# A change to a kernel

A Trainium2 kernel in raw Bass. Each change is traced through the code before it is run; then its result is given, and at the end why.

## The inputs

From the reference program:

~~~python
D_MODEL = 1024
BATCH = 1
SEQ = 512
DEPTH = 2
GRID_W = 64
CTX_LEN = 256
GROUP_W = D_MODEL // 4
D_MIX = 4 * GROUP_W
NA_HEADS = 4
NA_HD = GROUP_W // NA_HEADS
NA_KH = 8
NA_KW = 16
MLA_HEADS = 4
MLA_NOPE = 64
MLA_ROPE = 32
MLA_V = GROUP_W // MLA_HEADS
MLA_Q_RANK = 256
MLA_KV_RANK = 128
DIFF_HEADS = 4
DIFF_V = GROUP_W // DIFF_HEADS
DIFF_QK = DIFF_V // 2
SSD_D_INNER = GROUP_W
SSD_HD = 64
SSD_HEADS = SSD_D_INNER // SSD_HD
SSD_GROUPS = 2
SSD_STATE = 128
SSD_CONV = 5
SSD_CHUNK = 64
SSD_XBC = SSD_D_INNER + 2 * SSD_GROUPS * SSD_STATE
NA_IN = 3 * NA_HEADS * NA_HD
MLA_IN = MLA_Q_RANK + MLA_KV_RANK + MLA_ROPE
DIFF_IN = 2 * DIFF_HEADS * 2 * DIFF_QK + DIFF_HEADS * DIFF_V
SSD_IN = SSD_D_INNER + SSD_XBC + 2 * SSD_HEADS
N_IN = NA_IN + MLA_IN + DIFF_IN + SSD_IN
SPLIT_AT = [NA_IN, NA_IN + MLA_IN, NA_IN + MLA_IN + DIFF_IN]
ROPE_DIM = 32
ROPE_BASE = 10000.0
Q_BLOCK = 128
MOE_GROUPS = 4
MOE_EPG = 4
MOE_EXPERTS = MOE_GROUPS * MOE_EPG
MOE_TOP_K = 2
~~~

The reference program's inputs, by name, type and shape:

~~~text
x: float32 [1, 512, 1024]
c: float32 [1, 1024]
ctx: float32 [1, 256, 1024]
c_ctx: float32 [1024]
w_mod: float32 [2, 1024, 6144]
b_mod: float32 [2, 6144]
g_mix: float32 [2, 1024]
w_in: float32 [2, 1024, 2984]
w_out: float32 [2, 1024, 1024]
na_g_q: float32 [2, 64]
na_g_k: float32 [2, 64]
na_rel_bias: float32 [2, 4, 15, 31]
mla_g_qa: float32 [2, 256]
mla_w_qb: float32 [2, 256, 384]
mla_g_kva: float32 [2, 128]
mla_w_kvb: float32 [2, 128, 512]
mla_g_q: float32 [2, 96]
mla_g_k: float32 [2, 96]
diff_g_q: float32 [2, 32]
diff_g_k: float32 [2, 32]
diff_lambda: float32 [2, 4, 32]
diff_g_sub: float32 [2, 64]
ssd_conv_w: float32 [2, 5, 768]
ssd_conv_b: float32 [2, 768]
ssd_dt_bias: float32 [2, 2, 4]
ssd_a_log: float32 [2, 2, 4]
ssd_d: float32 [2, 2, 4]
ssd_g_norm: float32 [2, 256]
g_ffn: float32 [2, 1024]
moe_w_group: float32 [2, 1024, 4]
moe_b_group: float32 [2, 4]
moe_w_expert: float32 [2, 1024, 16]
moe_b_expert: float32 [2, 16]
moe_w_gate: float32 [2, 16, 1024, 512]
moe_w_up: float32 [2, 16, 1024, 512]
moe_w_down: float32 [2, 16, 512, 1024]
~~~

## The kernel

This version passes the check below. Parts that the changes do not touch are left out, as marked.

~~~python
from contextlib import ExitStack
import math
import numpy as np
import concourse.bass as bass
from concourse import mybir
ALU = mybir.AluOpType
ACT = mybir.ActivationFunctionType
AX = mybir.AxisListType
F32 = mybir.dt.float32
I32 = mybir.dt.int32
P = 128
D = 1024
# ... lines 13 to 26 left out
DQK = 32
# ... lines 28 to 39 left out
EXP, EPG, GROUPS, FF = 16, 4, 4, 512
# ... lines 41 to 118 left out
    for L in range(LAYERS):
# ... lines 120 to 143 left out
def build(nc, io, out):
    st = ExitStack()
    with st:
        sems = {}
        def S(name):
            if name not in sems:
                sems[name] = st.enter_context(nc.semaphore(name))
            return sems[name]
# ... lines 152 to 154 left out
        X = sb("arena", ARENA)
# ... lines 156 to 212 left out
        def streams(lo, hi):
            r = []
            if lo < CTX:
                r.append((1, lo, CTX))
            r.append((0, max(lo, CTX), hi))
# ... lines 218 to 220 left out
        def segs(lo):
            return [(0, 512), (512, N)] if lo == 0 else [(CTX, N)]
# ... lines 223 to 266 left out
        def grid_cols(v, lo, width):
            return bc(v[:, CTX + lo:CTX + lo + 1], (1, width), (GRID, 8))
# ... lines 269 to 285 left out
        for L in range(LAYERS):
# ... lines 287 to 294 left out
                    O_SLOT[u - 3], O_COL[u - 3], O_ENG[u - 3] = (slot_n - 1, 2 * P, f[-1][3]) if joined else (slot_n, 0, "d")
                    SET[u - 3] = (u - 3) % 2
                    slot_n += 0 if joined else 1
        def shared(u, q):
            return F_SLOT[u, q] in (O_SLOT[u - 1],) if u else False
        def slots_before(L, par):
            last = max(n for u, n in O_SLOT.items() if u < U0[L] + len(UN[L]))
            return (last + 2 - par) // 2
        def last_fill(u):
            return F_SLOT[u, len(fills(u)) - 1]
        def regions(u):
            return [2 * ((2 * u + k) % 3) for k in range(2)]
        def score_cols(u, k):
            b = regions(u)[k]
            w = {True: 512, False: 512 if ALLU[u][0] == "na" else N}[ALLU[u][2] < CT]
            return PS[:, b:b + 2, :].rearrange("p b n -> p (b n)")[:, 0:w]
        def prob(u, k, w=N):
            a = prob_at[(2 * u + k) % 6]
            return ar(a, w)
        PT_AT = [[PNK, PDK], list(PT_B)]
        def probT(u, k):
            a = PT_AT[SET[u]][k]
            return p[:, :, a:a + 256]
        def fill_dst(u, k, c0, nc_):
            if ALLU[u][2] < CT:
                return probT(u, k)[:, 0:CT, :]
            return probT(u, k)[:, c0:c0 + nc_, 0:P]
        def out_parts(u, o):
            g, h, t = ALLU[u]
            if g == "dif":
                return [(od[:, t + x, HD * h:HD * h + HD], o[:, x * HD:(x + 1) * HD], att_cols(2, u, 0)[:, x:x + 1])
                        for x in range(CT if t < CT else 1)]
            v = oT[:, (0 if g == "na" else 2) + h // 2]
            if t < CT:
                return [(v[:, 0:CTX], o[:, 0:CTX], None)]
            if g == "mla":
                return [(v[:, t * P:(t + 1) * P], o[:, 0:P], None)]
            j = t - CT
            return [(grid_cols(v, c0, w), bc(o[:, x:x + 1], (8, w), (1, 8)), None)
                    for c0, w, x in ([(16 * j + 8, 16, 0)] if j < 3 else [(GRID - 8, 8, 0), (0, 8, 64)])]
        def od_evacs(L, par):
            last = max(s for u, s in O_SLOT.items() if u < U0[L] + len(UN[L]) and ALLU[u][0] == "dif")
            return (last + 2 - par) // 2
        def near_blocks(kind, t, v, b):
            if t < CT:
                return [(v[:, 0:2, t * P:(t + 1) * P], PS[:, b, 0:2 * P].rearrange("p (q n) -> p q n", q=2))]
            r0 = 2 * (t - CT)
            return [(bc(v[:, 0, CTX + at + r0:CTX + at + r0 + 1], (N, 2), (1, 2), (8, w)),
                     bc(PS[:, b, c0:c0 + 1], (P, 2), (GRID, 2), (1, w)))
                    for c0, w, at in (((8, GRID - 8, 0), (0, 8, SEQ - 64)) if kind == 3 else ((0, GRID, 0),))]
        def fin_dst(L, f):
            half, i = FIN[L][f]
            c, t = 4 + 2 * half, out_tiles(L)[i]
            return bc(oT[:, c, t * P:t * P + 1], (P, 2), (N, 2), (1, P))
        KT = [[(kind, t) for kind in range(4) for t in (range(NT) if kind % 2 == 0 else out_tiles(L))] for L in range(LAYERS)]
        KT0 = [0, len(KT[0])]
        KTN = [[sum(1 for kind, _ in KT[L] if kind < q) for q in range(5)] for L in range(LAYERS)]
        KT_JOB = [{24 + q: [2 * q, 2 * q + 1] for q in range(6)}, {23 + q: [2 * q, 2 * q + 1] for q in range(5)}]
        KT_JOB[0].update({30 + q: [KTN[0][2] + q] for q in range(NT)})
        KT_JOB[1].update({28 + q: [KTN[1][2] + 3 * q + x for x in range(3)] for q in range(2)})
        NDK_SQ, NDK_SQRT, NDQ_SQ, NDQ_SQRT = [22, 22], [25, 25], [29, 27], [31, 28]
        def kt_evs(L, kind, par):
            return (KT0[L] + KTN[L][kind] + 1 - par) // 2
        FIN = [[(half, i) for half in range(2) for i in range(0, len(out_tiles(L)), 2)] for L in range(LAYERS)]
        FIN0 = [0, len(FIN[0])]
        FIN_AT = [len(UN[L]) - len(UN[L]) // 8 for L in range(LAYERS)]
        SU = []
        for L in range(LAYERS):
            o0, o1 = [0, 1, 2, 3, 4, 5], [1, 0, 5, 4, 3, 2]
            SU += [(L, dd, o[i]) for i in range(NT) for dd, o in ((0, o0), (1, o1))]
        YU = [0]
        for L, dd, t in SU:
            YU.append(YU[-1] + (1 if t in out_tiles(L) else 0))
        ITEMS = [rank_items(L)[0] for L in range(LAYERS)]
        NI = [len(it) for it in ITEMS]
        I0 = [0, NI[0]]
        SUBS = [[(k, q) for k, it in enumerate(ITEMS[L]) for q in range(it[2])] for L in range(LAYERS)]
        NS = [len(x) for x in SUBS]
        G0 = [0, NS[0]]
        def subs_through(L, r):
# ... lines 375 to 381 stand in the diff
            return k + 1 if k >= TAIL_I[L] else k
        def item_par(L, k):
            return ring_i(L, k) % 2
        def parity_items(L, k):
            return sum(1 for l2 in range(L + 1) for j in range(NI[l2]) if item_par(l2, j) == item_par(L, k) and (l2 < L or j < k))
        def stores(L, par, k):
            return 4 * sum(1 for l2 in range(L + 1) for j in range(NI[l2]) if item_par(l2, j) == par and (l2 < L or j < k))
        def slot_loads(n, L, pos):
            return sum(1 for l2 in range(L + 1) for j in range(EXP - 1)
                       if ring_e(l2, j) % n == ring_e(L, pos) % n and (l2 < L or j <= pos))
        def slot_before(n, L, pos):
            r = ring_e(L, pos) - n
            return None if r == TAIL_E[L] else r - 1 if r > TAIL_E[L] else r
        def next_item(L, g):
            k, q = SUBS[L][g]
            n = ITEMS[L][k][2]
            return k + 1 if q == max(n - 2, 0) and k + 1 < NI[L] else None
        OT0 = [0, NT]
        OTN = [NT, NT - CT]
        modrow_at = [(A_F + 8192, A_C + 12288), (A_F + 8128, A_F + 8640), (A_F + 8192, A_F + 8704)]
        silu_c = [ar(A_F + 8704, 32 * DC), ar(A_D + 4096, 32 * DC), ssd[:, 0:32 * DC]]
        def modrow(i):
            return ar(modrow_at[mod_part(i)][i % 2], 512)
        def mod_w(i):
            return ar(MOD_AT[i], 4096)
        rs = ar(A_F + 3264, N)
        wqb = ar(A_D, 768)
        wkvb = ar(A_D + XW, 512)
        sca = A_F + F_KM
        scs = A_F + F_KM + 3328
        nds = A_F + 8 * N
        def cT(t):
            return ar(scs + 384 * (t % 2), 384).rearrange("p (c n) -> p c n", c=3)
        def sq_m(t):
            return ar(scs + 768 + 768 * (t % 2), 768)
        def ncol(L, kind, n=P):
            return cols[0:n, COL_N + 4 * L + kind:COL_N + 4 * L + kind + 1]
        def att_cols(kind, u, k=0, n=4):
            a = 16 * kind + 4 * (u % 4) + (2 * k if ALLU[u][2] < CT else k)
            return att[:, a:a + n]
        def ratio_cols(u, n):
            return att[:, 48 + 2 * (u % 4):48 + 2 * (u % 4) + n]
        sq_dif = ar(A_D + 2048, NT * GW).rearrange("p (t d) -> p t d", t=NT)
        sq_scan = p[:, :, PSQ:PSQ + GW]
        near4 = ar(A_D, HEADS * 2 * NEAR).rearrange("p (h q n) -> p h q n", h=HEADS, q=2)
        wo_at = [A_E + c * D for c in range(3)] + [A_E + 4096 + c * D for c in range(3)] + [A_D, A_D + D]
        def wo(c, m):
            return ar(wo_at[c] + m * P, P)
        def sv(k):
            return ssd[:, k * 48:(k + 1) * 48].rearrange("p (t h) -> p t h", t=NT)
        def GMb(w):
            return ar(sca + 256 * (YU[w] % 2), 256)
        def Mall(w):
            return ar(sca + 512 + 512 * (YU[w] % 2), 512)
        def Mb(w, h):
            return Mall(w)[:, h * P:(h + 1) * P]
        def xdt(w):
            return ar(sca + 1536 + 256 * (w % 2), 256)
        def xdte(w):
            return ar(sca + 2048 + 256 * (w % 2), 256)
        def state(dd):
            return ar(sca + 2560 + 256 * dd, 256)
        ytmp = ar(sca + 3072, 256)
        yacc = ar(A_RAW, NT * GW).rearrange("p (t d) -> p t d", t=NT)
        ftok = ar(A_F, 2 * D).rearrange("p (b n) -> p b n", b=2)
        wr = ar(A_F + 2 * D + N, DC * 32).rearrange("p (k n) -> p k n", k=DC)
        RT = A_F + 4 * D
        def r_(off, n):
            return ar(RT + off, n)
        r_lg = r_(0, 120).rearrange("p (t n) -> p t n", t=NT)
        r_oh = [r_(420, 96).rearrange("p (t e) -> p t e", t=NT), r_(516, 96).rearrange("p (t e) -> p t e", t=NT)]
        r_pre = r_(852, (NT + 1) * EXP).rearrange("p (t e) -> p t e", t=NT + 1)
        lgT = ar(A_F + 2 * D, N)
        oh_row = ar(A_F + 6 * D, TOPK * NT * P).rearrange("p (k t n) -> p k t n", k=TOPK, t=NT)
        oh_blk = ar(A_F + 6 * D + TOPK * NT * P, TOPK * NT * NBMAX).rearrange("p (k t n) -> p k t n", k=TOPK, t=NT)
        r_sel = r_(612, 96).rearrange("p (t e) -> p t e", t=NT)
        def r6(k):
            return r_(168 + 6 * k, 6)
        def xg(par):
            return ar(M_X + par * D, D)
# ... lines 462 to 511 left out
        def _(sp):
# ... lines 513 to 547 left out
            for L in range(LAYERS):
# ... lines 549 to 614 left out
                def load_gate_up(pos):
                    e, r = expert_at(pos), ring_e(L, pos)
                    if pos >= 3:
                        q = slot_before(3, L, pos)
                        if q is None:
                            sp.wait_ge(S("xt_ps"), I0[L] + TAIL_I[L] + 1)
# ... lines 621 to 623 left out
                def load_down(pos):
                    e, r = expert_at(pos), ring_e(L, pos)
                    if pos >= 2:
                        q = slot_before(2, L, pos)
                        if q is None:
                            sp.wait_ge(S("xt_ps"), I0[L] + TAIL_I[L] + 1)
# ... lines 630 to 655 left out
                for pos in range(3, TAIL_E[L]):
                    load_gate_up(pos)
                    load_down(pos - 1)
                load_down(TAIL_E[L] - 1)
                lo, n_tail = tail_range(sp, L)
                with sp.Fori(0, n_tail) as i:
                    o = i + lo
                    e = sp.value_load(blk_e[0:1, bass.ds(i + (RANKED - 1), 1)], min_val=0, max_val=EXP - 1)
                    sp.wait_ge(S("t_pe"), 6 * o + (2 * L + 1))
                    sp.dma_start(gu_w(TAIL_E[L]), wgv[bass.ds(e, 1)].rearrange("e p k n -> p (e k) n")).then_inc(S("t_gu"), 16)
                    sp.wait_ge(S("t_pe"), 6 * o + (2 * L + 2))
                    sp.dma_start(down_w(TAIL_E[L]), wdv[bass.ds(e, 1)].rearrange("e p k n -> p (e k) n")).then_inc(S("t_wd"), 16)
                for pos in range(TAIL_E[L], EXP - 1):
# ... lines 669 to 676 left out
        def _(pe):
# ... lines 678 to 816 left out
            def attention(L):
# ... lines 818 to 820 left out
                def operands(u, k):
# ... lines 822 to 826 left out
                    lo = DQK * (2 * (h % 2) + k)
                    return qTn[lo:lo + DQK, 2 + h // 2], kTn[lo:lo + DQK, 2 + h // 2]
# ... lines 829 to 1077 left out
            def experts(L):
# ... lines 1079 to 1081 left out
                gu_free, wd_free = [subs_through(L, TAIL_E[L] - 3)], subs_through(L, TAIL_E[L] - 2)
                gt = first_sub(L, TAIL_I[L]) if TAIL_I[L] < NI[L] else NS[L]
# ... lines 1084 to 1133 left out
                def run(a, ga, gb):
                    x_transposes(a)
                    for g in range(ga, gb):
                        gate_up(g)
                        k = next_item(L, g)
                        if k is not None and k != TAIL_I[L]:
# ... lines 1140 to 1151 left out
                lo, n_tail = tail_range(pe, L)
                last_ones(gt)
                pe.wait_ge(S("xT_a"), I0[L] + TAIL_I[L])
                pe.wait_ge(S("xT_d"), I0[L] + TAIL_I[L])
                par = TAIL_I[L] % 2
                wg, wu, wd = gate_w(TAIL_E[L]), up_w(TAIL_E[L]), down_w(TAIL_E[L])
                with pe.Fori(0, n_tail) as i:
                    o = i + lo
# ... lines 1160 to 1185 left out
                if gt < NS[L]:
                    run(TAIL_I[L], gt, NS[L])
# ... lines 1188 to 1247 left out
        def _(act):
# ... lines 1249 to 1253 left out
            act.sem_inc(S("t_y"), 1)
# ... lines 1255 to 1470 left out
                    if O_ENG[u] != "a":
                        return
                    g, h, t = ALLU[u]
                    s, o = O_SLOT[u], PS[:, 6 + O_SLOT[u] % 2, O_COL[u]:512]
                    act.wait_ge(S("at_ps"), s + 1)
                    for dst, src, r in out_parts(u, o):
                        ins = act.activation(dst, src, ACT.Copy) if r is None else act.activation(dst, src, ACT.Copy, scale=r)
                    ins.then_inc(S(f"at_ev{s % 2}"), 1)
                for i in range(n + 3):
                    u = u0 + i
                    nf = len(fills(u - 2)) if 0 <= i - 2 < n else 0
                    if long_unit(L, i):
                        for q in range((nf + 1) // 2):
                            fill_evac(u - 2, q)
                        exps(u, 0)
                        for q in range((nf + 1) // 2, nf):
                            fill_evac(u - 2, q)
                        if i >= 3:
                            output(u - 3)
                        exps(u, 1)
                    else:
                        if nf:
                            fill_evac(u - 2, 0)
                        if i < n:
                            exps(u, 0)
                        for q in range(1, nf):
                            fill_evac(u - 2, q)
                        if i >= 3:
                            output(u - 3)
                        if i < n:
                            exps(u, 1)
                    if i == 0:
                        for n_ in range(KTN[L][3], KTN[L][4], 2):
                            key_evac(L, n_)
                    t0 = out_tiles(L)[0]
                    if i == FIN_AT[L]:
                        for par in range(2):
                            act.wait_ge(S(f"at_ev{par}"), od_evacs(L, par))
                        act.wait_ge(S("fin_in"), 2 * L + 1)
                        act.activation(sq_dif[:, t0:], od[:, t0:], ACT.Square).then_inc(S("fin_sq"), 1)
                    if i == FIN_AT[L] + 2:
                        act.wait_ge(S("var_f"), L + 1)
                        act.activation(ss[:, 5 * t0:30], ss[:, 5 * t0:30], ACT.Sqrt).then_inc(S("sqrt_f"), 1)
                for f in range(0, len(FIN[L]), 2):
                    act.wait_ge(S("fin_ps"), FIN0[L] + f + 1)
                    act.activation(fin_dst(L, f), PS[:, f, :].rearrange("p (t c n) -> p t c n", t=2, c=2), ACT.Copy
                                   ).then_inc(S("fin_ev0"), 1)
            def rows_and_route(L):
                n = OTN[L]
                for i in range(n):
                    act.wait_ge(S("ftok_ps"), OT0[L] + i + 1)
                    if cnt2(L, i):
                        act.wait_ge(S(f"f_out{i % 2}"), 16 * cnt2(L, i))
                    act.activation(ftok[:, i % 2, :], PS[:, 2 * (i % 2):2 * (i % 2) + 2, :].rearrange("p b n -> p (b n)"),
                                   ACT.Copy).then_inc(S("ftok_a"), 1)
                    act.wait_ge(S("ftok_a"), OT0[L] + i + 1)
                    t = out_tiles(L)[i]
                    act.dma_start(dram["f_rows"][t * P:(t + 1) * P, :], ftok[:, i % 2, :]).then_inc(S(f"f_out{i % 2}"), 16)
                if L == LAYERS - 1:
                    act.wait_ge(S("ftok_ps"), OT0[L] + OTN[L] + 1)
                    act.activation(gate_row, PS[:, 0:2, :].rearrange("p b n -> p (b n)"), ACT.Copy)
                    act.activation(gate_sub, PS[:, 2, 0:2 * P], ACT.Copy).then_inc(S("gates_ready"), 1)
                act.wait_ge(S("rt_in"), L + 1)
                act.activation(r_(120, 24), r_(120, 24), ACT.Exp)
                act.activation(r6(4), r6(4), ACT.Exp).then_inc(S("rt_exp"), 1)
            def experts(L):
                g0, it = G0[L], ITEMS[L]
                def x_evac(k):
                    n = SUB * it[k][2]
                    act.wait_ge(S("xt_ps"), I0[L] + k + 1)
                    act.activation(xT(item_par(L, k))[:, 0:512].rearrange("p (c n) -> p c n", c=4)[:, :, 0:n],
                                   PS[:, 0, :].rearrange("p (c n) -> p c n", c=4)[:, :, 0:n], ACT.Copy).then_inc(S("xT_a"), 1)
                def gate(g):
                    act.wait_ge(S("gu_ps"), g0 + g + 1)
                    if g >= 2:
                        act.wait_ge(S("h_done"), g0 + g - 1)
                    act.activation(silu_g(g), PS[:, 2 + g % 2, 0:P], ACT.Silu).then_inc(S("silu_done"), 1)
                def y_store(g):
                    k, sub = SUBS[L][g]
                    if L == 0:
# ... lines 1551 to 1556 stand in the diff
                    if sub == n - 1:
                        act.wait_ge(S("y_a"), g0 + g + 1)
                        for q in range(4):
                            act.dma_start(y_item(k)[0:SUB * n, q * 256:(q + 1) * 256].rearrange("(b s) c -> s b c", s=SUB),
                                          ysb(item_par(L, k))[32 * q:32 * q + 32, 0:n * 256].rearrange("s (b c) -> s b c", c=256)
                                          ).then_inc(S(f"y_out{item_par(L, k)}"), 16)
                gt = first_sub(L, TAIL_I[L]) if TAIL_I[L] < NI[L] else NS[L]
                def run(a, ga, gb):
                    x_evac(a)
                    for g in range(ga, gb):
                        gate(g)
                        k = next_item(L, g)
                        if k is not None and k != TAIL_I[L]:
                            x_evac(k)
                        if g > ga + 1:
                            y_store(g - 2)
                run(0, 0, gt)
                lo, n_tail = tail_range(act, L)
                y_store(gt - 2)
                y_store(gt - 1)
                par = TAIL_I[L] % 2
                with act.Fori(0, n_tail) as i:
                    o = i + lo
                    act.wait_ge(S("t_pe"), 6 * o + (2 * L + 3))
                    act.activation(xT(par)[:, 0:512], PS[:, 0, :], ACT.Copy).then_inc(S("t_act"), 1)
                    act.wait_ge(S("t_pe"), 6 * o + (2 * L + 4))
                    act.activation(t_hid, PS[:, 2, :], ACT.Silu).then_inc(S("t_act"), 1)
                    act.wait_ge(S("t_pe"), 6 * o + (2 * L + 7))
                    if L == 0:
                        act.wait_ge(S(f"y_out{par}"), 16 + 16 * stores(L, par, TAIL_I[L]))
                        act.wait_ge(S("t_y"), 16 * o + 1)
                        act.activation(ysb(par)[:, 0:512], PS[:, 5, :], ACT.Copy).then_inc(S("t_act"), 1)
                    else:
                        act.sem_inc(S("t_act"), 1)
                    act.wait_ge(S("t_act"), 3 * o + 3)
                    act.wait_ge(S("t_dve"), 4 * o + 4)
                    act.dma_start(dram["y_rows"].rearrange("(b p) n -> b p n", p=P)[bass.ds(i + NI[L], 1)]
                                  .rearrange("b p n -> p (b n)"), ysb(par)).then_inc(S("t_y"), 16)
                if gt < NS[L]:
                    run(TAIL_I[L], gt, NS[L])
                    y_store(NS[L] - 2)
                    y_store(NS[L] - 1)
                act.wait_ge(S("t_y"), 16 * (n_tail + lo) + 1)
                act.sem_inc(S("y_all"), 1)
            for L in range(LAYERS):
                if L == 0:
                    cond_silu(0)
                    tokens_in()
                else:
                    tile_norm()
                in_proj(L)
                attention(L)
                if L == 0:
                    cond_silu(1)
                    cond_silu(2)
                mid_norm(L)
                rows_and_route(L)
                experts(L)
        @block.vector
        def _(dve):
            link = Chain(dve, S("dve_chain"))
            dve.wait_ge(S("tables_in"), 32)
            mul = ALU.mult
            for t in range(NT):
                dve.wait_ge(S("tok_ps"), t + 1)
                dve.tensor_copy(hT[:, 4:8, t * P:(t + 1) * P],
                                PS[:, 2 * (t % 2) + 1, :].rearrange("p (c n) -> p c n", c=4)).then_inc(S("tok_d"), 1)
            def mod_evac(i):
                dve.wait_ge(S("wmod_used"), 4 * (i + 1))
                if i >= 2:
                    dve.wait_ge(S("modc_ps"), i - 1)
                dve.tensor_copy(modrow(i), PS[:, mod_banks(i)[0] + i % 2, :]).then_inc(S("mod_ev"), 1)
            def mod_sum(i):
                L, n = mod_jobs[i]
                dve.wait_ge(S("modc_ps"), i + 1)
                dve.tensor_reduce(mod4[:, L, 4 * n:4 * n + 4, :],
                                  bc(PS[:, mod_banks(i)[1] + i % 2, 0:1], (P, 4), (1, 2), (32, 4)), AX.X, ALU.add)
            def mod_scale(L, j0, j1, ws):
                if L == 0 and j0 == 0:
                    dve.wait_ge(S("tables_in"), 32)
# ... lines 1637 to 2044 left out
            def route(L):
# ... lines 2046 to 2125 left out
                link(dve.tensor_scalar(base2, base2, float(P), float(P * (NI[L] + 1) - 1), mul, ALU.add))
# ... lines 2127 to 2163 left out
            def experts(L):
# ... lines 2165 to 2178 left out
                def y_gated(g):
                    k, sub = SUBS[L][g]
                    dve.wait_ge(S("dn_ps"), g0 + g + 1)
                    if sub == 0:
                        dve.wait_ge(S(f"y_out{item_par(L, k)}"), 16 + 16 * stores(L, item_par(L, k), k))
                        if k == TAIL_I[L] + 1:
                            dve.wait_ge(S("t_y"), 16 * (n_tail + lo) + 1)
# ... lines 2186 to 2199 left out
                gt = first_sub(L, TAIL_I[L]) if TAIL_I[L] < NI[L] else NS[L]
                def run(a, ga, gb):
                    x_evac(a)
                    for g in range(ga, gb):
                        up(g)
                        k = next_item(L, g)
                        if k is not None and k != TAIL_I[L]:
# ... lines 2207 to 2217 left out
                lo, n_tail = tail_range(dve, L)
                last_ones(gt)
                par = TAIL_I[L] % 2
                with dve.Fori(0, n_tail) as i:
                    o = i + lo
# ... lines 2223 to 2229 left out
                    dve.wait_ge(S(f"y_out{par}"), 16 + 16 * stores(L, par, TAIL_I[L]))
                    dve.wait_ge(S("t_y"), 16 * o + 1)
# ... lines 2232 to 2239 left out
                if gt < NS[L]:
                    run(TAIL_I[L], gt, NS[L])
# ... lines 2242 to 2294 left out
        def _(pool):
            pool.memset(zt[:, :], 0.0).then_inc(S("zeros"), 1)
            for L in range(LAYERS):
# ... lines 2298 to 2312 left out
                def token_rows(k):
                    n = SUB * ITEMS[L][k][2]
                    if k >= 2:
                        pool.wait_ge(S("xt_ps"), I0[L] + (k if TAIL_I[L] <= k <= TAIL_I[L] + 1 else k - 1))
# ... lines 2317 to 2319 left out
                for k in range(TAIL_I[L]):
                    token_rows(k)
                pool.wait_ge(S("xt_ps"), I0[L] + TAIL_I[L] - 1)
                lo, n_tail = tail_range(pool, L)
                with pool.Fori(0, n_tail) as i:
                    o = i + lo
                    pool.wait_ge(S("t_pe"), 6 * o + (2 * L + 1))
                    pool.tensor_copy(slot1[:, 0:1], slots[:, bass.ds(i + NI[L], 1)]).then_inc(S("t_slot"), 1)
                    pool.wait_ge(S("t_slot"), o + 1)
                    pool.nop(nofuse=True)
                    pool.indirect_dma_start(
                        out=xg(TAIL_I[L] % 2), out_offset=None, in_=dram["f_rows"],
                        in_offset=bass.IndirectOffsetOnAxis(ap=slot1[:, 0:1], axis=0)).then_inc(S("t_xg"), 16)
                for k in range(TAIL_I[L], NI[L]):
                    token_rows(k)
                for k in range(2):
                    pool.wait_ge(S(f"y_out{k}"), 16 + 16 * stores(L, k, NI[L]))
# ... lines 2337 to 2381 left out
~~~

## The check

Each version is built for the chip and then run in the instruction-level simulator with its race detector on. The run must end, and the outputs must be finite and agree with the reference within bounds. A version can fail by a data race, a semaphore race, a deadlock, NaN or inf, wrong values, a read of memory that it has not written, or a refusal by the build. The simulator fills memory that was never written with NaN and refuses most reads of bytes that still belong to an earlier tile.

## Change 1, to the kernel above

~~~diff
--- before.py
+++ after.py
@@ -375,7 +375,7 @@
             return G0[L] + sum(1 for k, _ in SUBS[L] if ITEMS[L][k][0] <= r)
         def first_sub(L, k):
             return SUBS[L].index((k, 0))
-        TAIL_E, TAIL_I = [EXP - 1, 12], [NI[0], 12]
+        TAIL_E, TAIL_I = [13, 12], [16, 12]
         def ring_e(L, pos):
             return pos + 1 if pos >= TAIL_E[L] else pos
         def ring_i(L, k):
@@ -1551,6 +1551,8 @@
                         act.wait_ge(S("dn_ps"), g0 + g + 1)
                         if sub == 0:
                             act.wait_ge(S(f"y_out{item_par(L, k)}"), 16 + 16 * stores(L, item_par(L, k), k))
+                            if k == TAIL_I[L] + 1:
+                                act.wait_ge(S("t_y"), 16 * (n_tail + lo) + 1)
                         act.activation(ysb(item_par(L, k))[:, sub * 256:(sub + 1) * 256], PS[:, 5 + g % 2, 0:256], ACT.Copy
                                        ).then_inc(S("y_a"), 1)
                     n = it[k][2]
~~~

### Trace

1. Hunk 1 sets `TAIL_E[0]` from 15 to 13 and `TAIL_I[0]` from `NI[0]` to 16. This moves layer 0's dynamic tail loop between items 15 and 16. It touches ring indices, the slots of `gu_w`, `down_w`, `xg`, `xT` and `ysb`, and every wait written with these constants. Hunk 2 adds a wait on `t_y` in the Scalar engine's `y_store`, under `L == 0`, at `k == TAIL_I[L] + 1`.

2. Can `n_tail` and `lo` be unbound in `y_store`? `run(0, 0, gt)`, `y_store(gt - 2)` and `y_store(gt - 1)` handle k ≤ 15. The new branch needs k = 17, reached only in `run(TAIL_I[L], gt, NS[L])`, after `lo, n_tail = tail_range(act, L)`. Both names are bound by then.

3. Gate/up weight ring in layer 0: positions 0..12 keep rings 0..12, the tail has ring 13, and positions 13 and 14 have rings 14 and 15. Three slots: the tail uses slot 1, last held by ring 10, and `subs_through(L, TAIL_E[L] - 3)` gives rank 10. Position 13 follows ring 11; position 14 follows ring 12. Ring 16, which would follow the tail, is never loaded.

4. Down weights, two slots: the tail's ring 13 follows ring 11, matching `TAIL_E[L] - 2`. Position 13 (ring 14) follows ring 12. Position 14 (ring 15) follows the tail: `slot_before` returns None and SP waits for `xt_ps >= I0 + 17`. The transposes of item 16 come after the tail matmuls on TensorE, whose matmuls complete in program order, so the slot is free.

5. Could SP deadlock? It loads positions 13 and 14 only after its tail loop. Items 0..15 must therefore use ranks up to 12 only, and item 16 must start rank 13. `rank_items` is left out, so this alignment cannot be read. It asks for three extra items over one per rank. Nothing printed contradicts it.

6. Gather buffer `xg`: the tail has ring 16, parity 0. Its previous user is item 14, and the pool waits `xt_ps >= TAIL_I - 1 = 15`. Item 16 has ring 17, parity 1, after item 15: it waits for 16. Item 17 has ring 18, parity 0, after the tail: it waits for 17, so item 16's transposes follow the tail's. Item 18, if present, also waits for 17, which covers item 16. All four distances are right.

7. Output buffer `ysb`: the first tail trip waits `y_out0 >= 16 + 16*stores(0, 0, 16)`. Even items 0..14 number 8, so stores is 32 and the value 528; each item adds four times 16. A middle trip waits `t_y >= 16*o + 1`. Item 16 uses `ysb(1)`, with stores 32 for the odd items. Item 17 uses `ysb(0)`, which the tail DMAs read. Its `y_out0` target is still 528 and says nothing about the tail. The added `16 * (n_tail + lo) + 1` demands all tail stores. With n_tail = 0 it asks for 1, given by `act.sem_inc(S("t_y"), 1)`. Later parity-0 writes follow it on the same engine.

8. Does the Vector engine's tail half of `ysb(0)` race with item 17? The tail DMA is issued after `t_dve >= 4*o + 4`, and the new wait covers that DMA. The write is ordered.

9. PSUM bank 5 after the tail: the Scalar engine reads `PS[:, 5, :]` in layer 0, unlike layer 1. Could TensorE's down product for item 16 overwrite it? That product needs the hidden values from `gate(gt)`. The Scalar engine runs `gate(gt)` after waiting `t_act >= 3*o + 3` and `t_dve >= 4*o + 4` in the last trip. Both evacuations are complete before the Silu exists, even if the left-out TensorE wait is weaker.

10. Store pipeline: the first run stores through gt-3, then gt-2 and gt-1. The second stores gt..NS-3, then the last two. This needs at least two subs after the tail; ranks 13 and 14 supply them if step 5's alignment holds. `next_item` skips k = 16 through `k != TAIL_I[L]`, and the second run begins with `x_evac(16)`.

11. Counts into layer 1: `stores`, `slot_loads` and `parity_items` sum over both layers through the ring functions. `t_pe` offsets of two per layer do not depend on the tail's place. The final `stores(L, k, NI[L])` and `t_y` waits still cover every store.

12. Riskiest new access: the Scalar write of `ysb(0)` for item 17 against the tail's DMA read, closed by the added `t_y` wait. No printed fault remains; the residual risk is the unseen item alignment and left-out waits. The forecast is a pass.

Verdict before the run: it passes the check (chance of passing: 80 in 100).

### Result

The version passed the check. It also gave the right result on a Trainium2 chip.

## Why change 1 passed

A near version failed with a data race:

~~~text
RaceCondition: Single-core race (core 0)
WRITE(arena) without proper synchronization with prior op READ(arena) that updates t_y to 17, but this WRITE only waited on t_y >= 1. The prior op is SDMA packets on HWDGE queue of Activation (qActDynamicHW) engines 0,1,2,3,4,5,6,7,8,9,10,11,12,13,14,15 (#70 on engine 0).
[cut]
~~~

From that version to this one:

~~~diff
--- before.py
+++ after.py
@@ -1552,4 +1552,6 @@
                         if sub == 0:
                             act.wait_ge(S(f"y_out{item_par(L, k)}"), 16 + 16 * stores(L, item_par(L, k), k))
+                            if k == TAIL_I[L] + 1:
+                                act.wait_ge(S("t_y"), 16 * (n_tail + lo) + 1)
                         act.activation(ysb(item_par(L, k))[:, sub * 256:(sub + 1) * 256], PS[:, 5 + g % 2, 0:256], ACT.Copy
                                        ).then_inc(S("y_a"), 1)
~~~

Layer 0's tail now sits between items 15 and 16, so ordinary items follow it. The easiest break is the output buffer. `par = TAIL_I[L] % 2` gives 0, so the tail fills `ysb(0)` and sends it out by a DMA that increments `t_y`. Item 16 has ring 17 and uses `ysb(1)`; item 17 has ring 18 and writes `ysb(0)` again. Its `y_out0` target is still 16 + 16·32 = 528, because `stores` counts only ordinary items, so it says nothing of the tail's DMA.

In the near version the message reports a WRITE to the arena that waited only for `t_y >= 1`, against a DMA read on the Activation queue that takes `t_y` to 17. The value 1 is the first tail trip's `16 * o + 1` with o = 0, and 17 is one full DMA later. The message does not name the write, but the only lines that differ put a `t_y` wait before the Scalar copy in `y_store` for item 17, and with them the race is gone. The added wait asks for `16 * (n_tail + lo) + 1`, which is 17 after one trip. The Vector engine's `y_gated` already carries the same wait.

The rule, from the DMA skill page: only the full semaphore increment shows that the transfer is complete. Scalar queue order after issuing the DMA does not show that its read has finished.

The trace in hindsight. The forecast was right. Step 7 decided it: it found that item 17's `y_out0` target stays at 528 and that only the added `t_y` wait covers the tail's store. Step 2 says too narrowly that k = 17 is reached only in `run(TAIL_I[L], gt, NS[L])`: the calls `y_store(NS[L] - 2)` and `y_store(NS[L] - 1)` after it can reach item 17 too, but they also come after `tail_range`, so its conclusion holds. Recounted: rings 13, 14 and 15 for the tail and positions 13 and 14, eight even items before 16, and 16·1 + 1 = 17 all stand. Step 8 treats only the Vector engine's tail half. Step 5 rested on the left-out `rank_items`, step 9 noted an unseen TensorE wait, and step 10 leaned on step 5. The pass settles these for the run tested, the loads of positions 13 and 14 not hanging included.

To carry over. To carry over, when a dynamic loop is moved ahead of ordinary items that reuse its buffer, check on every engine that writes the buffer that the first reuse waits for the loop's own DMA semaphore at its full final count, itself or through an engine that has waited for it, since the items' store counter does not include the loop's stores.
